# A change to a kernel

A Trainium2 kernel in Tile. Each change is traced through the code before it is run; then its result is given, and at the end why.

## The inputs

From the reference program:

~~~python
D_MODEL = 1024
BATCH = 1
SEQ = 256
DEPTH = 2
GROUP_WIDTH = D_MODEL // 4
N_GROUPS = 5
MIX_WIDTH = N_GROUPS * GROUP_WIDTH
POOL_WINDOWS = (2, 4, 8, 16)
POOL_CH = GROUP_WIDTH // len(POOL_WINDOWS)
CONV_WIDTH = 31
SHORT_CONV_WIDTH = 3
DIFF_HEADS = 4
DIFF_HEAD_DIM = GROUP_WIDTH // (2 * DIFF_HEADS)
MEM_HEADS = 4
MEM_HEAD_DIM = GROUP_WIDTH // MEM_HEADS
N_MEM = 256
Q_BLOCK = 128
PEER_HEADS = 8
PEER_N_KEYS = 128
PEER_N_EXPERTS = PEER_N_KEYS * PEER_N_KEYS
PEER_TOPK = 16
PEER_QUERY_DIM = 256
PEER_HALF = PEER_QUERY_DIM // 2
PEER_CHUNK = 128
EPS = 1e-6
IN_COLS = 10 * GROUP_WIDTH
IN_SPLITS = (GROUP_WIDTH, 3 * GROUP_WIDTH, 6 * GROUP_WIDTH, 9 * GROUP_WIDTH)
CHUNK = 64
N_MIXERS = 2
CONV_WIDTH_2 = 4
D_RNN = D_MODEL
LRU_BLOCKS = 8
LRU_BLOCK_W = D_RNN // LRU_BLOCKS
RG_C = 8.0
GDN_HEAD_DIM = 128
GDN_HEADS = max(4, D_MODEL // GDN_HEAD_DIM)
GDN_DK = GDN_HEAD_DIM
GDN_DV = GDN_HEAD_DIM
GDN_HK = GDN_HEADS * GDN_DK
GDN_HV = GDN_HEADS * GDN_DV
def setup_inputs(seed=0):
    out = dict(first_inputs(seed))
    for name, value in second_inputs(seed + 1).items():
        if name != "x":
            out[name + "_2"] = value
    return out
def setup_inputs(seed=0):
    import zlib
    import numpy as np
    out = dict(_drawn_inputs(seed))
    spreads = {}
    factors = {'conv_ln_g': 4.605,
     'conv_ln_b': 5.542,
     'diff_qk_norm': 3.674,
     'diff_subln': 5.76,
     'mem_norm': 3.932,
     'mem_qk_norm': 4.085,
     'norm_ffn': 7.346,
     'ada_b_2': 2.859,
     'norm_g_2': 7.913,
     'final_g_2': 8.646,
     'lru_conv_b_2': 8.0,
     'lru_gate_b_2': 24.492,
     'gdn_onorm_g_2': 32.459}
    for name, (base, spread) in spreads.items():
        noise = np.random.default_rng([zlib.crc32(name.encode()), seed]).standard_normal(out[name].shape)
        drawn = base * np.exp(spread * noise) if base else spread * noise
        out[name] = jnp.asarray(drawn.astype(out[name].dtype))
    for name, factor in factors.items():
        out[name] = (out[name] * factor).astype(out[name].dtype)
    return out
~~~

## The kernel

This version passes the check below. Parts that the changes do not touch are left out, as marked.

~~~python
import math
from collections import deque
from contextlib import ExitStack, contextmanager
import numpy as np
import concourse.bass as bass
import concourse.tile as tile
from concourse import mybir
F32 = mybir.dt.float32
F32R = mybir.dt.float32r
BF = mybir.dt.bfloat16
I32 = mybir.dt.int32
U32 = mybir.dt.uint32
AF = mybir.ActivationFunctionType
OP = mybir.AluOpType
AX = mybir.AxisListType
PSUM = bass.MemoryType.PSUM
L = 2
T = 256
# ... lines 19 to 45 left out
def pack(inp):
    cols = np.empty((128, NCOLS), np.float32)
    for (k, l), (o, w) in COLS.items():
        a = np.asarray(inp[k])
        a = a[l] if k not in ("c_2",) else a[0]
        if k in ("conv_dw", "sconv_w", "lru_conv_w_2", "gdn_conv_w_2"):
            taps = a.shape[0]
            a = a.reshape(taps, -1, 128).transpose(2, 1, 0)
        elif k in ("diff_qk_norm", "mem_qk_norm"):
            a = np.tile(a, (1, 128 // a.shape[1])).T
# ... lines 56 to 64 left out
def consts():
# ... lines 66 to 74 left out
    alibi = np.stack([-np.float32(2.0 ** (-2.0 * (h + 1))) * dist for h in range(4)], 1).astype(np.float32)
    return pool, alibi
class K:
# ... lines 78 to 86 left out
        self.seq, self.raws, self.tiles = [], deque(), deque()
# ... lines 88 to 101 left out
    def setup(self):
# ... lines 103 to 105 left out
        row = self.ring.tile([128, D], F32, name="raw", bufs=RAW)
# ... lines 107 to 120 left out
        for n in range(2):
            self.mm(self.g0[n], self.triu[0:1, :], row[0:1, n * 512:(n + 1) * 512])
# ... lines 123 to 141 left out
                self.tc.tile_pool(name="sm", bufs=2) as self.sm:
# ... lines 143 to 153 left out
    def row(self, k, l=0):
# ... lines 155 to 174 left out
    def spawn(self, g):
        self.bg.append(g)
    def pump(self, n=1):
        for _ in range(n):
# ... lines 179 to 186 left out
    def fill(self):
        self.credit = min(self.credit + self.rate, 2 * self.rate)
        for lane in (self.bg, self.slow):
            for _ in range(len(lane)):
                if self.credit <= 0:
                    return
                g = lane.popleft()
# ... lines 194 to 199 left out
    def drain(self):
        while self.slow:
            self.fill()
        while self.bg:
            self.pump()
    def together(self, gens):
        q = deque(gens)
        while q:
# ... lines 208 to 215 left out
    def step(lane):
        while lane:
            try:
                next(lane[0])
                return
            except StopIteration:
                lane.popleft()
    def ps(self, dt=F32):
        return self.pp.tile([128, 512], dt, name="ps")
    def mm(self, out, lhsT, rhs, start=True, stop=True, skip=False):
        self.nc.tensor.matmul(out, lhsT, rhs, start=start, stop=stop, skip_group_check=skip)
    def mm3(self, out, a, b, start, stop, skip=False):
        self.mm(out, a[0], b[0], start, False, skip)
        self.mm(out, a[0], b[1], False, False, skip)
        self.mm(out, a[1], b[0], False, stop, skip)
    def tr(self, out, in_):
        self.nc.tensor.transpose(out, in_, self.ident)
    def evac(self, out, in_, scale=None, eng=None):
# ... lines 234 to 236 left out
        if eng == "act":
            if scale is None:
                self.nc.scalar.activation(out, in_, AF.Copy)
            else:
                self.nc.scalar.activation(out, in_, AF.Copy, scale=scale)
        elif scale is None:
            self.nc.vector.tensor_copy(out, in_)
        else:
            self.nc.vector.tensor_scalar(out, in_, scale, None, op0=OP.mult)
    def split(self, x, h, l, low="vector", later=None, dve=False):
        if dve:
            self.nc.vector.tensor_copy(h, x)
        else:
            self.nc.scalar.activation(h, x, AF.Copy)
# ... lines 251 to 258 left out
    def advance(self, ahead=2, later=None, dve=False):
        n = len(self.seq)
        later = self.later if later is None else later
        while self.parted < min(n, self.used + ahead):
# ... lines 263 to 270 left out
    def load(self, upto):
        while self.loaded < upto:
# ... lines 273 to 279 left out
    def clear(self, l):
# ... lines 281 to 284 left out
        src = zero[:, None, :].to_broadcast([128, 4, 256])
# ... lines 286 to 313 left out
    def gemm_T(self, xT, arr, i):
        v = self.ps().rearrange("p (j t) -> p j t", j=2)
        for j in range(2):
# ... lines 317 to 321 left out
            for n, (k, x) in enumerate(pairs):
                self.mm(v[:, j, :], w[0][:, k, :], x[:, k, :], k == 0 and x is xT[0], False)
                if n % 4 == 3:
                    self.tick()
            for k in range(8):
                self.mm(v[:, j, :], w[1][:, k, :], xT[0][:, k, :], False, k == 7)
# ... lines 328 to 330 left out
    def gemm_tok(self, xT, arr, i):
        v = self.ps().rearrange("p (c n) -> p c n", c=2)
        for kh in range(2):
            w = [t.rearrange("p (k n) -> p k n", n=256) for t in self.weight(arr, i + kh)]
            for p, x in ((0, xT[0]), (0, xT[1]), (1, xT[0])):
                for c in range(2):
                    for k in range(4):
                        self.mm(v[:, c, :], x[:, 4 * kh + k, c * 128:(c + 1) * 128], w[p][:, k, :],
# ... lines 339 to 341 left out
    def wide(self, zT, order, arr, slots=None):
        acc = [[self.ps() for n in range(2)] for c in range(2)]
        last = len(order) - 1
        def mm(o, c, n, w, p, z):
            for k in range(2):
                b = order[o] if slots is None else slots[order[o]]
                self.mm(acc[c][n], z[:, 2 * b + k, c * 128:(c + 1) * 128],
                        w[p].rearrange("p (k n) -> p k n", n=512)[:, k, :],
                        o + k + p == 0 and z is zT[0], o == last and k == 1 and p == 1)
        def wait(o):
            while self.ready is not None and order[o] not in self.ready:
                self.tick()
        three = ((0, zT[0]), (0, zT[1]), (1, zT[0]))
        for o in range(last):
            wait(o)
            for n in range(2):
                w = self.weight(arr, 2 * o + n)
                for p, z in three:
                    for c in range(2):
                        mm(o, c, n, w, p, z)
# ... lines 362 to 364 left out
        def tail():
            for c in range(2):
                for n in range(2):
                    for p, z in three:
                        mm(last, c, n, w[n], p, z)
# ... lines 370 to 375 left out
    def absorb(self, c, n):
        acc, gate = self.acc
        s = slice(n * 512, (n + 1) * 512)
# ... lines 379 to 385 left out
    def enter(self, xs, g, out, shift=None, between=None):
        nc = self.nc
        ss = [self.tp.tile([128, 5], F32, name="abq") for c in range(2)]
        half = [slice(n * 512, (n + 1) * 512) for n in range(2)]
# ... lines 390 to 392 left out
        def square(c, n):
            q = ss[c]
            nc.scalar.activation(junk, self.x[:, c, half[n]], AF.Square, accum_out=q[:, n:n + 1])
            if shift is not None:
                nc.gpsimd.tensor_mul(xs[:, c, half[n]], self.x[:, c, half[n]], g[:, half[n]])
            if n:
                nc.scalar.activation(q[:, 3:4], q[:, 1:2], AF.Sqrt, bias=q[:, 2:3], scale=1.0 / D)
        def bias(c):
            nc.vector.tensor_scalar(ss[c][:, 2:3], ss[c][:, 0:1], 1.0 / D, EPS, op0=OP.mult, op1=OP.add)
        def scale(c, ns=(0, 1)):
            rs = ss[c][:, 4:5]
            if 0 in ns:
                nc.vector.reciprocal(rs, ss[c][:, 3:4])
# ... lines 406 to 419 left out
        def chain():
# ... lines 421 to 424 left out
            bias(0)
# ... lines 426 to 429 left out
            scale(0, [0])
            yield
            add(1, 1)
            bias(1)
            square(1, 1)
            scale(0, [1])
# ... lines 436 to 440 left out
            while calls[0] < 7:
                yield
            scale(1)
# ... lines 444 to 446 left out
        with self.ordered("DVE", "Activation", "PE", "Pool"):
            if between is None:
                for _ in chain():
# ... lines 450 to 453 left out
                for _ in t1:
# ... lines 455 to 458 left out
            else:
# ... lines 460 to 474 left out
                while todo or low:
# ... lines 476 to 479 left out
    def rsqrt(self, ss, n, shape, name, pool=None):
        pool = pool or self.sm
        sd = pool.tile(shape, F32, name=name + "s")
        self.nc.scalar.activation(sd, ss, AF.Sqrt, bias=self.eps, scale=1.0 / n)
        rs = pool.tile(shape, F32, name=name + "r")
        self.nc.vector.reciprocal(rs, sd)
        return rs
    def rsq(self, ss, n, shape, name, pool=None):
        v = self.nc.vector
        m, y, t = [(pool or self.sm).tile(shape, F32, name=name + k) for k in "myt"]
# ... lines 490 to 503 left out
    def rms(self, x, n, name, junk):
        ss = self.sm.tile([128, 2], F32, name=name + "q")
        self.nc.scalar.activation(junk[:, 0, :n], x[:, 0, :], AF.Square, accum_out=ss[:, 0:1])
        self.nc.vector.scalar_tensor_tensor(junk[:, 1, :n], x[:, 1, :], 1.0, x[:, 1, :], op0=OP.mult, op1=OP.mult,
                                            accum_out=ss[:, 1:2])
# ... lines 509 to 511 left out
    def turn(self, xs, c, out, later=None, src=None):
        cs = slice(c * 128, (c + 1) * 128)
        for k4 in range(0, 8, 4):
            ps = self.ps()
            for k in range(4):
                self.tr(ps[:, k * 128:(k + 1) * 128], xs[:, c if src is None else src, (k4 + k) * 128:(k4 + k + 1) * 128])
            self.split(ps.rearrange("p (k t) -> p k t", k=4), out[0][:, k4:k4 + 4, cs], out[1][:, k4:k4 + 4, cs],
                       later=later)
            yield
    def bank(self):
        while self.live >= self.limit:
# ... lines 523 to 530 stand in the diff
        return t
    def headnorm(self, y, nh, hd, col, out, name):
        nc = self.nc
        n = 2 * nh
        v = y.rearrange("p c (h d) -> p (c h) d", d=hd)
        sq = self.wk.tile([128, n, hd], F32, name="sq" + name, bufs=1)
        nc.scalar.activation(sq, v, AF.Square)
        yield
        yield
        ss = self.sm.tile([128, n], F32, name="hs" + name)
        nc.vector.tensor_reduce(ss, sq, axis=AX.X, op=OP.add)
        yield 0.6
        rs = yield from self.rsq(ss, hd, [128, n], "hr" + name)
        nc.vector.tensor_mul(v, v, rs[:, :, None].to_broadcast([128, n, hd]))
        yield 0.6
        for _ in range(HWAIT[self.layer]):
            yield
        pt = yield from self.bank()
        for j in range(2):
            for c in range(2):
                self.tr(pt[:, j * T + c * 128:j * T + (c + 1) * 128], y[:, c, j * 128:(j + 1) * 128])
        yield
        nc.scalar.activation(out.rearrange("p j t -> p (j t)"), pt, AF.Copy, scale=col)
        self.free()
# ... lines 555 to 558 left out
    def slot(self, g):
        while ZSLOT[g] and not self.mdone:
            yield
        return 2 * ZSLOT[g]
    def mem_prep(self, l):
# ... lines 564 to 573 left out
        for c in range(2):
# ... lines 575 to 577 left out
            for _ in range(MWAIT):
                yield
            ss = self.tp.tile([128, 3], F32, name="abq")
            for n in range(2):
                junk = self.ps()
                nc.scalar.activation(junk, m[:, n * 512:(n + 1) * 512], AF.Square, accum_out=ss[:, n:n + 1])
# ... lines 584 to 592 left out
    def into_z(self, l, g, ps):
# ... lines 594 to 596 left out
        for j in range(2):
            self.nc.scalar.activation(zh[:, j, :], ps[:, j, :], AF.Copy, scale=gc[:, j:j + 1])
        yield
        for j in range(2):
            self.nc.vector.scalar_tensor_tensor(zl[:, j, :], ps[:, j, :], gc[:, j:j + 1], zh[:, j, :],
                                                op0=OP.mult, op1=OP.subtract)
        self.ready.add(g)
        yield 0.8
    def finish_tok(self, l, g, y):
        ss = self.sm.tile([128, 2], F32, name=f"ftq{g}")
        junk = self.wk.tile([128, 2, 256], F32, name=f"fsq{g}", bufs=1)
        for c in range(2):
            self.nc.scalar.activation(junk[:, c, :], y[:, c, :], AF.Square, accum_out=ss[:, c:c + 1])
# ... lines 610 to 614 left out
        ps = yield from self.bank()
        p = ps.rearrange("p (j t) -> p j t", j=2)
        for j in range(2):
            for c in range(2):
                self.tr(p[:, j, c * 128:(c + 1) * 128], y[:, c, j * 128:(j + 1) * 128])
        yield
        yield from self.into_z(l, g, p)
        self.free()
    def spread_rms(self, sq, name):
        ps = yield from self.bank()
        for c in range(2):
            for j in range(2):
                self.mm(ps[:, c:c + 1], sq[:, j, c * 128:(c + 1) * 128], self.ones, j == 0, j == 1)
        yield
        rs = yield from self.rsq(ps[:, 0:2], 256, [128, 2], name)
        self.free()
        bc = yield from self.bank()
        for c in range(2):
            self.mm(bc[:, c * 128:(c + 1) * 128], rs[:, c:c + 1].to_broadcast([128, 128]), self.ident)
        yield
        return bc
    def finish_T(self, l, g, y):
# ... lines 637 to 646 left out
        self.free()
# ... lines 648 to 652 left out
    def conv_mixer(self, l, gate, a, pw):
        nc = self.nc
        nc.scalar.activation(gate, gate, AF.Tanh, scale=0.5)
# ... lines 656 to 676 left out
        mu = yield from self.bank()
        for j in range(2):
            self.mm(mu[:, :T], mean, h[:, j, :], j == 0, j == 1)
        yield
        yield
        nc.vector.tensor_sub(h, h, mu[:, None, :T].to_broadcast([128, 2, T]))
        self.free()
# ... lines 684 to 694 left out
        nc.vector.tensor_mul(h, h, bc[:, None, :T].to_broadcast([128, 2, T]))
        self.free()
        yield 0.8
        for j in range(2):
            nc.scalar.activation(gate[:, j, :], h[:, j, :], AF.Tanh, bias=lgb[:, 2 + j:3 + j], scale=lgb[:, j:j + 1])
# ... lines 700 to 705 left out
        y = yield from self.bank()
        for j in range(2):
            for k in range(2):
                self.mm(y[:, j * T:(j + 1) * T], pw[:, k, j * 128:(j + 1) * 128], h[:, k, :], k == 0, k == 1)
# ... lines 710 to 712 left out
        self.free()
# ... lines 714 to 735 left out
    def pool_mixer(self, l, u, bd, poolm):
        yield
        pd = self.wk.tile([128, 2, T], F32, name="pd", bufs=1)
        ps = yield from self.bank()
        for j in range(2):
            for g in range(2):
                for c in range(2):
                    self.mm(ps[g * 64:(g + 1) * 64, j * T:(j + 1) * T], u[:, c, (2 * j + g) * 64:(2 * j + g + 1) * 64],
# ... lines 744 to 750 left out
        for j in range(2):
            self.mm(ps[:, j * T:(j + 1) * T], bd[:, j, :], pd[:, j, :])
# ... lines 753 to 756 left out
        self.free()
        yield
        yield from self.finish_T(l, 0, u)
    def lam(self, l):
        nc = self.nc
        lp = self.rowload("diff_lambda", l).rearrange("p (a b d) -> p a b d", a=2, b=2)
        pr = self.sm.tile([128, 2, 32], F32, name="lpr")
        self.tc.keep_in_program_order(nc.vector.tensor_mul(pr, lp[:, :, 0, :], lp[:, :, 1, :]))
        s = self.sm.tile([128, 2], F32, name="lps")
        nc.vector.tensor_reduce(s, pr, axis=AX.X, op=OP.add)
        e = self.sm.tile([128, 2], F32, name="lpe")
        self.tc.keep_in_program_order(nc.scalar.activation(e, s, AF.Exp))
        o = self.xp.tile([128, 1], F32, name="lam")
# ... lines 770 to 825 stand in the diff
            yield
        sq = self.wk.tile([128, 2, 256], F32, name="fsq2", bufs=1)
        o = V["o"]
        nc.scalar.activation(sq, o, AF.Square)
        yield
        yield
        ss = self.sm.tile([128, 8], F32, name="dss")
        nc.vector.tensor_reduce(ss, sq.rearrange("p c (h d) -> p (c h) d", d=64), axis=AX.X, op=OP.add)
        yield 0.6
        rs = yield from self.rsq(ss, 64, [128, 8], "dsr")
        nc.vector.tensor_scalar(rs, rs, 1.0 - (0.8 - 0.6 * math.exp(-0.3 * l)), None, op0=OP.mult)
        ov = o.rearrange("p c (h d) -> p (c h) d", d=64)
        nc.vector.tensor_mul(ov, ov, rs[:, :, None].to_broadcast([128, 8, 64]))
        yield 0.6
        nc.vector.tensor_mul(ov, ov, V["sub"][:, None, :].to_broadcast([128, 8, 64]))
        yield 0.6
        yield from self.finish_tok(l, 2, o)
    def mem_lane(self, units, lane, V):
        nc = self.nc
# ... lines 845 to 867 stand in the diff
            yield
        r = self.sm.tile([128, 8], F32, name="mr")
        nc.vector.reciprocal(r, V["sum"])
        yv = V["o"].rearrange("p c (h d) -> p (c h) d", d=64)
        nc.vector.tensor_mul(yv, yv, r[:, :, None].to_broadcast([128, 8, 64]))
        yield 0.7
        yield from self.finish_tok(l, 4, V["o"])
    def normed(self, V, key, y, nh, hd, col, name):
        out = self.wk.tile([128, 2, T], F32, name="T" + name, bufs=1)
        yield from self.headnorm(y, nh, hd, col, out, name)
        V[key] = out
# ... lines 879 to 884 left out
    def mixing(self, l):
# ... lines 886 to 889 left out
        self.limit, self.live, self.ready = BANKS, 0, set()
        xs = self.xp.tile([128, 2, D], F32, name="xs")
        xT = self.parts("xT")
        alibi = self.xp.tile([128, 2, 4, T], F32, name="alibi")
# ... lines 894 to 896 left out
        M, V = {"n": 0}, {"n": 0, "alibi": alibi}
        mk = []
        def keys():
            while not self.mready:
                self.tick()
            mk.append(self.kept(self.gemm_tok(self.mT, f"w_mem_kv{l}", 0), "mk"))
        def memory():
            self.spawn(self.normed(M, "k", mk[0], *mn, mq[:, 1:2], "mk"))
            M["v"] = self.kept(self.gemm_tok(self.mT, f"w_mem_kv{l}", 2), "mv")
            self.mdone = True
        def both():
            keys()
            memory()
        self.enter(xs, self.rowload("norm_mix", l) if l else self.g0, xT, None, both if l else None)
        nc.sync.dma_start(pw, A["conv_pw"][l].rearrange("(k p) n -> p k n", p=128))
        V["sub"] = self.rowload("diff_subln", l)
        nc.gpsimd.memset(bd, 0.0)
        for g in range(2):
            nc.sync.dma_start(bd[g * 64:(g + 1) * 64, :, g * 64:(g + 1) * 64],
                              A["pool_w"][l].rearrange("(j g) c d -> g c j d", g=2)[g])
# ... lines 917 to 923 stand in the diff
            if not l:
                self.spawn(self.mem_prep(l))
            V["lam"] = self.lam(l)
            gate = self.kept(self.gemm_T(xT, w, 0), "cgate")
            a = self.kept(self.gemm_T(xT, w, 2), "ca")
            self.spawn(self.conv_mixer(l, gate, a, pw))
            nc.sync.dma_start(alibi, A["alibi"].rearrange("(c p) g t -> p c g t", p=128))
            self.spawn(self.normed(V, "q", self.kept(self.gemm_tok(xT, w, 4), "dq"), *dn, dq[:, 0:1], "dq"))
            self.spawn(self.normed(V, "k", self.kept(self.gemm_tok(xT, w, 6), "dk"), *dn, dq[:, 1:2], "dk"))
            V["v"] = self.kept(self.gemm_tok(xT, w, 8), "dv")
            for i in range(2):
                self.spawn(self.diff_lane(units[i::2], f"d{i}", V))
            self.spawn(self.diff_end(l, V))
            self.spawn(self.normed(M, "q", self.kept(self.gemm_tok(xT, w, 10), "mq"), *mn, mq[:, 0:1], "mq"))
            if not l:
# ... lines 939 to 945 stand in the diff
            cg = self.kept(self.gemm_T(xT, w, 12), "scg")
            h = self.kept(self.gemm_T(xT, w, 14), "sh")
            self.spawn(self.sconv_mixer(l, cg, h, self.kept(self.gemm_T(xT, w, 16), "sbg")))
            self.spawn(self.pool_mixer(l, self.kept(self.gemm_tok(xT, w, 18), "pu"), bd, poolm))
            self.limit = WBANKS
            while self.live > WBANKS:
                self.tick()
            self.acc = self.wide(self.zT, ZORDER, f"w_out{l}", ZSLOT), None
        self.drain()
        self.tick, self.ready = self.pump, None
# ... lines 956 to 962 left out
    def outer(self, dst, a):
        o = 0
        for r0, r1, n in ((0, 1, 16), (1, 2, 8), (2, 4, 5), (4, 8, 3), (8, 16, 1)):
            m = r1 - r0
            d = dst[:, :, o:o + m * n].rearrange("p a (m n) -> p a m n", n=n)
            self.nc.vector.tensor_tensor(d, a[:, :, 0, r0:r1, None].to_broadcast([128, 2, m, n]),
                                         a[:, :, 1, None, 0:n].to_broadcast([128, 2, m, n]), op=OP.add)
            o += m * n
    def route(self, s, at, val):
        nc, sm = self.nc, self.sm
# ... lines 973 to 991 left out
        nc.vector.tensor_tensor(oh, pf[:, :, None].to_broadcast([128, 16, 54]),
                                self.iota[:, None, 0:54].to_broadcast([128, 16, 54]), op=OP.is_equal)
        yield
        nc.scalar.activation(best[:, 0:16], best[:, 0:16], AF.Exp, bias=best[:, 16:17], accum_out=best[:, 17:18])
        nc.vector.tensor_mul(oh, oh, cand[:, 1, None, :].to_broadcast([128, 16, 54]))
        yield
        nc.vector.tensor_reduce(af, oh, axis=AX.X, op=OP.add)
        nc.vector.reciprocal(best[:, 17:18], best[:, 17:18])
# ... lines 1000 to 1002 left out
    def slots(self, at, val, ix):
        nc, sm = self.nc, self.sm
        w = sm.tile([128, 16, 54], F32, name="oh", bufs=1).rearrange("p a b -> p (a b)")
        f = w[:, :256].rearrange("p (j n) -> p j n", j=2)
        for j, n in enumerate((14, 7)):
            i = w[:, 256 + 128 * j:384 + 128 * j].bitcast(U32)
            nc.vector.tensor_scalar(i, at, n, 127, op0=OP.logical_shift_right, op1=OP.bitwise_and)
            nc.scalar.activation(f[:, j, :], i, AF.Copy)
            yield
        ps = self.ps()
        for j, x in enumerate((f[:, 0, :], f[:, 1, :], val)):
            self.tr(ps[:, j * 128:(j + 1) * 128], x)
        for j in range(3):
            nc.scalar.activation(ix[j], ps[:, j * 128:(j + 1) * 128], AF.Copy)
# ... lines 1017 to 1021 left out
    def peer(self, l):
# ... lines 1023 to 1037 left out
        with tc.tile_pool(name="vp", bufs=2) as self.wk, tc.tile_pool(name="xv", bufs=1) as self.xp:
            self.spawn(self.adas() if l else self.mem_prep(1))
# ... lines 1040 to 1042 left out
    def experts(self, l, xT, big, skT, sc0, sc1):
        nc, sm = self.nc, self.sm
# ... lines 1045 to 1048 left out
        def scores(h, q_):
            qT = big[:, 120 + h % 4 * 2:122 + h % 4 * 2, :]
            nc.scalar.activation(qT, q_, AF.Copy)
            yield
            ps = self.ps().rearrange("p (c n) -> p c n", c=2)
            for c in range(2):
                for j in range(2):
                    self.mm(ps[:, c, j * 128:(j + 1) * 128], qT[:, j, c * 128:(c + 1) * 128], skT[:, 2 * h + j, :])
            yield
            nc.scalar.activation(sc0[:, h].rearrange("p j k -> p (j k)"), ps[:, 1, :], AF.Copy)
            s = big[:, 104 + h, :]
            nc.scalar.activation(s, ps[:, 0, :], AF.Copy)
# ... lines 1061 to 1063 left out
        def routing():
# ... lines 1065 to 1069 left out
            for h in range(H):
                while len(heads) <= h:
                    yield
                at = sm.tile([128, 16], U32, name="at", bufs=H)
# ... lines 1074 to 1080 left out
            for h in range(H):
                if h < H - 1:
                    load(h + 1)
                k = slice(16 * h, 16 * h + 16)
# ... lines 1085 to 1087 left out
        def scatter():
            i1T, i2T, gT = ix
            held, done = deque(), deque()
            def hots(g):
                o2, o1 = [sm.tile([128, 4, 128], F32, name=n) for n in ("o2", "o1")]
                for q in range(4):
                    t = slice(4 * g + q, 4 * g + q + 1)
# ... lines 1095 to 1097 left out
            def sums():
                g, o1, o2 = held.popleft()
                ps = self.ps().rearrange("p (q n) -> p q n", q=4)
                for q in range(4):
                    self.mm(ps[:, q, :], o2[:, q, :], o1[:, q, :])
                done.append((g, ps))
            def into():
# ... lines 1105 to 1108 left out
                if e < 128:
                    nc.scalar.activation(v[:, e:, :], ps[:, e:, :], AF.Copy)
# ... lines 1111 to 1113 left out
            while not routed:
# ... lines 1115 to 1123 left out
            while held or done:
# ... lines 1125 to 1139 left out
        def tick():
# ... lines 1141 to 1144 left out
            while evac:
# ... lines 1146 to 1163 left out
        while rt or sct:
# ... lines 1165 to 1174 left out
    def v_pass(self, l, big):
# ... lines 1176 to 1178 left out
        def mm(e, ch, cl, w, c, ns=range(2)):
            cs = slice(c * 128, (c + 1) * 128)
            for x, p in ((ch, 0), (cl, 0), (ch, 1)):
                for n in ns:
                    self.mm(acc[c][n], x[:, cs], w[p][:, n * 512:(n + 1) * 512],
                            e == 0 and x is ch and not p, e == 127 and p == 1)
# ... lines 1185 to 1195 left out
        for e in range(128):
# ... lines 1197 to 1200 left out
            if e < END[l]:
                for c in range(2):
                    mm(e, ch, cl, w, c)
# ... lines 1204 to 1207 left out
        def tail():
# ... lines 1209 to 1213 left out
            with self.ordered("PE"):
                for t, c, n in order:
                    mm(*t, c, [n])
# ... lines 1217 to 1222 left out
    def ada(self, i):
# ... lines 1224 to 1228 left out
        tiles = deque()
# ... lines 1230 to 1237 left out
        for n in range(3):
# ... lines 1239 to 1251 left out
            for m in range(2):
                s = slice(m * 512, (m + 1) * 512)
# ... lines 1254 to 1259 left out
                self.mm(ps[0:1, :], self.ones, acc[:, s])
# ... lines 1261 to 1265 left out
    def softplus(self, out, u, shape, name):
        nc, sm = self.nc, self.sm
        e = sm.tile(shape, F32, name=name + "e")
        nc.scalar.activation(e, u, AF.Abs)
        nc.scalar.activation(e, e, AF.Exp, scale=-1.0)
        z = sm.tile(shape, F32, name=name + "z")
# ... lines 1272 to 1274 left out
        nc.vector.reciprocal(z, z)
        nc.vector.tensor_mul(z, z, e)
        z2 = sm.tile(shape, F32, name=name + "y")
        nc.vector.tensor_mul(z2, z, z)
        p = sm.tile(shape, F32, name=name + "p")
# ... lines 1280 to 1301 left out
    def lru(self):
        nc, A, xp, wk = self.nc, self.A, self.xp, self.wk
        self.rate = LTICK
        self.limit, self.live, self.ready = LBANKS, 0, set()
# ... lines 1306 to 1331 left out
        def half(m):
# ... lines 1333 to 1335 left out
            for j in range(4):
                while ("x", 2 * m + j // 2) not in done or (m and "exp" not in done):
                    yield
                b = b0 + j
                ps = yield from self.bank()
                for k in range(2):
                    self.mm(ps[:, k * T:(k + 1) * T], gw[:, k, b, :], xb[:, b, :])
                yield
                yield
                nc.scalar.activation(rg[:, j, :], ps[:, 0:T], AF.Sigmoid, bias=gb[:, b:b + 1])
                nc.scalar.activation(ig[:, j, :], ps[:, T:], AF.Tanh, bias=gh[:, b:b + 1], scale=0.5)
                self.free()
# ... lines 1348 to 1350 left out
            for i in range(2):
                s = slice(2 * i, 2 * i + 2)
                nc.vector.scalar_tensor_tensor(xv[:, s], ig[:, s], 1.0, xv[:, s], op0=OP.add, op1=OP.mult)
                yield 0.7
            while "decay" not in done:
# ... lines 1356 to 1358 left out
            for j in range(4):
                b = b0 + j
                nc.scalar.activation(a[:, j, :], rg[:, j, :], AF.Exp, scale=sp[:, b:b + 1])
                nc.scalar.activation(th[:, j, :], rg[:, j, :], AF.Tanh, scale=sh[:, b:b + 1])
                yield
            nc.scalar.activation(th, th, AF.Sqrt, scale=0.25)
# ... lines 1365 to 1368 left out
            for i in range(2):
                s = slice(2 * i, 2 * i + 2)
# ... lines 1371 to 1378 left out
                while ("z", n) not in done:
                    yield
                ts = slice(2 * n, 2 * n + 2)
# ... lines 1382 to 1387 left out
        self.spawn(decay())
        for n in range(4):
            ps = self.gemm_T(hT, "lru_in", 2 * n)
            self.spawn(conv(n, self.taps(ps, cw[:, 8 * n:8 * n + 8], cb[:, 2 * n:2 * n + 2], LFIRST)))
            if n % 2:
                self.spawn(half(n // 2))
        for n in range(4):
            ps = self.gemm_T(hT, "lru_in", 8 + 2 * n)
            t = wk.tile([128, 2, T], F32, name="lth")
            nc.scalar.activation(t, ps, AF.Tanh, scale=0.5)
            nc.vector.scalar_tensor_tensor(zs[:, 2 * n:2 * n + 2, :], t, 1.0, ps, op0=OP.add, op1=OP.mult)
            done.add(("z", n))
        self.limit = 4
        while self.live > 4:
# ... lines 1402 to 1409 left out
    def taps(self, ps, w, bias=None, first="act"):
# ... lines 1411 to 1413 left out
        nc.scalar.activation(p[:, :, 3:], ps, AF.Copy)
        def rest(out):
            for j in range(2):
                b = 0.0 if bias is None else bias[:, j:j + 1]
                s = w[:, 4 * j + 3:4 * j + 4]
                if first == "act":
                    nc.scalar.activation(out[:, j, :], p[:, j, 3:], AF.Identity, scale=s, bias=b)
# ... lines 1421 to 1430 left out
    def twice_silu(self, out, y, name):
        t = self.wk.tile(list(y.shape), F32, name=name)
        self.nc.scalar.activation(t, y, AF.Tanh, scale=0.5)
# ... lines 1434 to 1437 left out
    def gdn(self):
        nc, A, xp, wk, sm = self.nc, self.A, self.xp, self.wk, self.sm
        self.rate = GTICK
        self.limit, self.live, self.ready = GBANKS, 0, set()
# ... lines 1442 to 1445 left out
        quads = [slice(32 * a, 32 * a + 32) for a in range(4)]
# ... lines 1447 to 1460 left out
        at = [xp.tile([128, D], F32, name="gat0"), xp.tile([128, D], F32, name="gat")]
# ... lines 1462 to 1464 left out
        V = {}
        done = set()
        def consts():
# ... lines 1468 to 1477 left out
            pin(nc.scalar.activation(strilr, stril, AF.Copy))
            pin(nc.scalar.activation(identr, self.ident, AF.Copy))
            nc.vector.tensor_scalar(negr, stril[:, None, :].to_broadcast([128, 4, 128]), -32768.0, None, op0=OP.mult)
        def q4(ap):
            return ap.rearrange("p (q n) -> p q n", q=4)
        def col4(t):
            return t[:, :, None].to_broadcast([128, 4, 128])
        def tokens():
# ... lines 1486 to 1489 left out
            pab = yield from self.bank()
# ... lines 1491 to 1495 left out
            nc.scalar.activation(abT, pab[0:16, :T], AF.Copy)
# ... lines 1497 to 1505 left out
            for c in range(2):
                nc.vector.tensor_add(u[:, c, :], ab[c][:, 0:8], dtb)
                nc.scalar.activation(beta[:, c, :], ab[c][:, 8:16], AF.Tanh, scale=0.5)
            self.free()
# ... lines 1510 to 1514 left out
            nc.scalar.activation(ea, alog, AF.Exp)
            yield
            nc.vector.tensor_scalar(ea, ea, -1.0, None, op0=OP.mult)
            nc.vector.tensor_mul(g, g, ea[:, None, :].to_broadcast([128, 2, 8]))
            for _ in range(TWAIT):
# ... lines 1520 to 1522 left out
            pg = yield from self.bank()
            for c in range(2):
                self.mm(pg[:, c * 8:c * 8 + 8], self.triu, g[:, c, :])
            self.mm(pg[:, 16:24], stril, g[:, 0, :])
# ... lines 1527 to 1529 left out
            nc.scalar.activation(eg, pg[:, 0:24].rearrange("p (a b) -> p a b", b=8), AF.Exp)
            self.free()
# ... lines 1532 to 1538 left out
        def qk(which, n, conv):
# ... lines 1540 to 1545 left out
            for _ in range(QWAIT):
                yield
            if hg not in nb:
                nb[hg] = None
                nb[hg] = yield from self.bank()
            while nb[hg] is None:
                yield
            for j in range(2):
                r = quads[2 * which + j]
                nc.tensor.matmul(nb[hg][r, :T], sel[:, n % 2, :], y[:, j, :], start=(hg, which) not in once,
                                 stop=(hg, which) in once, tile_position=(0, r.start))
# ... lines 1557 to 1559 left out
        def norms(hg):
            while squares[hg] < 8:
                yield
            ps = nb[hg]
            hs = slice(4 * hg, 4 * hg + 4)
            ss = wk.tile([128, T], F32, name="gss", bufs=1)
            nc.scalar.activation(ss, ps[:, :T], AF.Copy)
            yield
            yield
            for c in range(2):
                self.tr(ps[:, T + c * 128:T + (c + 1) * 128], ss[:, c * 128:(c + 1) * 128])
# ... lines 1571 to 1574 left out
            self.free()
# ... lines 1576 to 1579 left out
            nc.vector.reciprocal(V["nk", hg], y[:, :, 0, :])
# ... lines 1581 to 1583 left out
            while "tokens" not in done:
                yield
            nc.vector.tensor_mul(V["brk", hg], V["beta"][:, :, hs], V["rk", hg])
            dk = xp.tile([128, 4], F32, name=f"gdk{hg}")
            nc.vector.tensor_mul(dk, V["rk", hg][:, 0, :], V["eg"][:, 2, hs])
            yield 0.2
            done.add(("norms", hg))
            for c in range(2):
                self.spawn(inverse(hg, c))
            pt = yield from self.bank()
            for q in range(4):
                self.tr(pt[:, q * 128:(q + 1) * 128], kq[:, 4 * hg + q, 0, 0:128])
# ... lines 1596 to 1601 left out
            self.free()
            done.add(("kd", hg))
        def vals(n, conv):
# ... lines 1605 to 1607 left out
            pt = yield from self.bank()
            for j in range(2):
                for c in range(2):
                    self.tr(pt[:, j * T + c * 128:j * T + (c + 1) * 128], y[:, j, c * 128:(c + 1) * 128])
# ... lines 1612 to 1623 left out
        def inverse(hg, c):
            cs, hs = slice(c * 128, (c + 1) * 128), slice(4 * hg, 4 * hg + 4)
# ... lines 1626 to 1671 left out
            for lev in range(1, 5):
# ... lines 1673 to 1678 left out
                for q in range(4):
                    for r in quads:
                        nc.tensor.matmul(pp[r, 0, q, :], mt[r, q, r], even(Xd[r, q:q + 1, :]), start=True, stop=True,
                                         tile_position=(r.start, r.start))
# ... lines 1683 to 1687 left out
                for q in range(4):
                    for r in quads:
                        nc.tensor.matmul(pp[r, 1, q, :], XTd[r, q, :], P[r, q, :], start=True, stop=True,
                                         tile_position=(r.start, r.start))
# ... lines 1692 to 1698 left out
            X = wk.tile([64, 4, 64], F32, name="gX")
# ... lines 1700 to 1707 left out
            for a in (0, 64):
                lo, hi = slice(a, a + 32), slice(a + 32, a + 64)
                for q in range(4):
                    nc.tensor.matmul(pp[hi, 0, q, :], mt[lo, q, hi], Xd[lo, q, :], start=True, stop=True,
                                     tile_position=(a, a + 32))
# ... lines 1713 to 1719 left out
            for a in (0, 64):
                lo, hi = slice(a, a + 32), slice(a + 32, a + 64)
                for q in range(4):
                    if not a:
                        nc.tensor.matmul(pp[hi, 1, q, :], XTd[hi, q, :], P[hi, q, :], start=True, stop=True,
                                         tile_position=(a + 32, a + 32))
                    nc.tensor.matmul(pp[lo, 1, q, :], P[hi, q, :], XTd[hi, q, :], start=True, stop=True,
                                     tile_position=(a + 32, a))
# ... lines 1728 to 1806 left out
        def ends(hg, c):
            while heads[hg, c] < 4 or "z" not in done:
                yield
            hs = slice(4 * hg, 4 * hg + 4)
# ... lines 1811 to 1858 left out
        self.limit = 4
# ... lines 1860 to 1864 left out
    def final(self, out):
# ... lines 1866 to 1882 left out
        def scale(c):
# ... lines 1884 to 1983 left out
def layout(inputs):
    inp = {k: np.asarray(v) for k, v in inputs.items()}
    cols, rows = pack(inp)
    pool, alibi = consts()
# ... lines 1988 to 2023 left out
~~~

## The check

Each version is built for the chip and then run in the instruction-level simulator with its race detector on. The run must end, and the outputs must be finite and agree with the reference within bounds. A version can fail by a data race, a semaphore race, a deadlock, NaN or inf, wrong values, a read of memory that it has not written, or a refusal by the build. The simulator fills memory that was never written with NaN and refuses most reads of bytes that still belong to an earlier tile. Tile gives a tile its slot at its first write; tiles of one tag take their slots in the order in which the code first writes them, while other ready work may be reordered; a deadlock over slots is found when the kernel is built.

## Change 1, to the kernel above

~~~diff
--- before.py
+++ after.py
@@ -523,8 +523,13 @@
             yield
         self.live += 1
         return self.ps()
-    def free(self):
-        self.live -= 1
+    def banks(self, n):
+        while self.live + n > self.limit:
+            yield
+        self.live += n
+        return [self.ps() for _ in range(n)]
+    def free(self, n=1):
+        self.live -= n
     def kept(self, ps, name, eng="act"):
         t = self.wk.tile([128, 2, 256], F32, name=name, bufs=1)
         self.evac(t, ps, eng=eng)
@@ -770,56 +775,66 @@
         nc.vector.tensor_sub(o, e[:, 0:1], e[:, 1:2])
         nc.vector.tensor_scalar(o, o, 0.8 - 0.6 * math.exp(-0.3 * l), None, op0=OP.add)
         return o
-    def attend(self, ps, a, v, h, o, lane):
-        for k in range(2):
-            self.tr(ps[:, k * 128:(k + 1) * 128], a[:, k * 128:(k + 1) * 128])
-        yield
-        yield
-        aT = self.wk.tile([128, T], F32, name="aT" + lane, bufs=1)
-        self.nc.scalar.activation(aT, ps[:, :T], AF.Copy)
-        yield
-        yield
-        for k in range(2):
-            self.mm(ps[:, T:T + 64], aT[:, k * 128:(k + 1) * 128], v[:, k, h * 64:(h + 1) * 64], k == 0, k == 1)
-        yield
-        yield
-        self.nc.vector.tensor_copy(o[:, h * 64:(h + 1) * 64], ps[:, T:T + 64])
-        self.free()
-        yield 0.15
+    def attend(self, ps, a, v, h0, o, lane):
+        n = a.shape[1]
+        for h in range(n):
+            for k in range(2):
+                i = 2 * (h % 2) + k
+                self.tr(ps[h // 2][:, i * 128:(i + 1) * 128], a[:, h, k * 128:(k + 1) * 128])
+            if h % 2:
+                yield
+        yield
+        aT = self.wk.tile([128, n, 2, 128], F32, name="aT" + lane, bufs=1)
+        for m in range(n // 2):
+            self.nc.scalar.activation(aT[:, 2 * m:2 * m + 2], ps[m].rearrange("p (h k t) -> p h k t", h=2, k=2), AF.Copy)
+        yield
+        yield
+        out = ps[1 if n == 2 else 0]
+        for h in range(n):
+            for k in range(2):
+                self.mm(out[:, h * 64:(h + 1) * 64], aT[:, h, k, :], v[:, k, (h0 + h) * 64:(h0 + h + 1) * 64], k == 0, k == 1)
+        yield
+        yield
+        self.nc.vector.tensor_copy(o[:, h0 * 64:(h0 + n) * 64], out[:, :n * 64])
+        self.free(2)
+        yield 0.1 * n
     def diff_lane(self, units, lane, V):
         nc = self.nc
         scale = 32.0 ** -0.5
         while "q" not in V or "k" not in V:
             yield
-        for c, h in units:
-            hs = slice(h * 32, (h + 1) * 32)
-            ps = yield from self.bank()
-            pv = ps.rearrange("p (j t) -> p j t", j=2)
-            for j in range(2):
-                nc.tensor.matmul(pv[:, j, :], V["q"][hs, j, c * 128:(c + 1) * 128], V["k"][hs, j, :], start=True,
-                                 stop=True, tile_position=(h * 32, 0))
-            yield
-            yield
-            s = self.wk.tile([128, 2, T], F32, name="ds" + lane, bufs=1)
-            nc.vector.scalar_tensor_tensor(s, pv, scale, V["alibi"][:, c, h, None, :].to_broadcast([128, 2, T]),
-                                           op0=OP.mult, op1=OP.add)
-            yield 0.7
-            t = self.sm.tile([128, 6], F32, name="dt" + lane)
-            nc.vector.tensor_reduce(t[:, 0:2], s, axis=AX.X, op=OP.max, negate=True)
-            yield 0.6
-            for j in range(2):
-                nc.scalar.activation(s[:, j, :], s[:, j, :], AF.Exp, bias=t[:, j:j + 1], accum_out=t[:, 2 + j:3 + j])
-            yield
-            yield
-            nc.vector.reciprocal(t[:, 4:6], t[:, 2:4])
-            yield 0.1
-            nc.vector.tensor_scalar(s[:, 1, :], s[:, 1, :], t[:, 5:6], V["lam"], op0=OP.mult, op1=OP.mult)
-            yield 0.3
-            a = self.wk.tile([128, T], F32, name="da" + lane, bufs=1)
-            nc.vector.scalar_tensor_tensor(a, s[:, 0, :], t[:, 4:5], s[:, 1, :], op0=OP.mult, op1=OP.subtract)
-            yield 0.4
-            yield from self.attend(ps, a, V["v"], h, V["o"][:, c, :], lane)
-            V["n"] += 1
+        for c, h0 in units:
+            ps = yield from self.banks(2)
+            pv = [p.rearrange("p (j t) -> p j t", j=2) for p in ps]
+            for i in range(2):
+                hs = slice((h0 + i) * 32, (h0 + i + 1) * 32)
+                for j in range(2):
+                    nc.tensor.matmul(pv[i][:, j, :], V["q"][hs, j, c * 128:(c + 1) * 128], V["k"][hs, j, :], start=True,
+                                     stop=True, tile_position=(hs.start, 0))
+                yield
+            yield
+            s = self.wk.tile([128, 2, 2, T], F32, name="ds" + lane, bufs=1)
+            t = self.sm.tile([128, 2, 6], F32, name="dt" + lane)
+            for i in range(2):
+                nc.vector.scalar_tensor_tensor(s[:, i], pv[i], scale,
+                                               V["alibi"][:, c, h0 + i, None, :].to_broadcast([128, 2, T]),
+                                               op0=OP.mult, op1=OP.add)
+                yield 0.7
+                nc.vector.tensor_reduce(t[:, i, 0:2], s[:, i], axis=AX.X, op=OP.max, negate=True)
+                yield 0.6
+                for j in range(2):
+                    nc.scalar.activation(s[:, i, j, :], s[:, i, j, :], AF.Exp, bias=t[:, i, j:j + 1],
+                                         accum_out=t[:, i, 2 + j:3 + j])
+            yield
+            for i in range(2):
+                yield
+                nc.vector.reciprocal(t[:, i, 4:6], t[:, i, 2:4])
+                nc.vector.tensor_scalar(s[:, i, 1, :], s[:, i, 1, :], t[:, i, 5:6], V["lam"], op0=OP.mult, op1=OP.mult)
+                nc.vector.scalar_tensor_tensor(s[:, i, 0, :], s[:, i, 0, :], t[:, i, 4:5], s[:, i, 1, :],
+                                               op0=OP.mult, op1=OP.subtract)
+                yield 0.8
+            yield from self.attend(ps, s[:, :, 0, :], V["v"], h0, V["o"][:, c, :], lane)
+            V["n"] += 2
     def diff_end(self, l, V):
         nc = self.nc
         while V["n"] < 8:
@@ -845,23 +860,30 @@
         scale = 64.0 ** -0.5
         while "q" not in V or "k" not in V:
             yield
-        for c, h in units:
-            j, hs = h // 2, slice((h % 2) * 64, (h % 2) * 64 + 64)
-            ps = yield from self.bank()
-            self.mm(ps[:, :T], V["q"][hs, j, c * 128:(c + 1) * 128], V["k"][hs, j, :])
-            yield
-            yield
-            mx = self.sm.tile([128, 1], F32, name="mmx" + lane)
-            nc.vector.tensor_reduce(mx, ps[:, :T], axis=AX.X, op=OP.max, negate=True)
-            nc.vector.tensor_scalar(mx, mx, scale, None, op0=OP.mult)
-            yield 0.4
-            a = self.wk.tile([128, T], F32, name="da" + lane, bufs=1)
-            i = c * 4 + h
-            nc.scalar.activation(a, ps[:, :T], AF.Exp, bias=mx, scale=scale, accum_out=V["sum"][:, i:i + 1])
-            yield
-            yield
-            yield from self.attend(ps, a, V["v"], h, V["o"][:, c, :], lane)
-            V["n"] += 1
+        for c in units:
+            ps = yield from self.banks(2)
+            for h in range(4):
+                j, hs = h // 2, slice((h % 2) * 64, (h % 2) * 64 + 64)
+                self.mm(ps[j][:, (h % 2) * T:(h % 2 + 1) * T], V["q"][hs, j, c * 128:(c + 1) * 128], V["k"][hs, j, :])
+                if h % 2:
+                    yield
+            yield
+            mx = self.sm.tile([128, 4], F32, name="mmx" + lane)
+            a = self.wk.tile([128, 4, T], F32, name="da" + lane, bufs=1)
+            for j in range(2):
+                m = mx[:, 2 * j:2 * j + 2]
+                nc.vector.tensor_reduce(m, ps[j].rearrange("p (h t) -> p h t", h=2), axis=AX.X, op=OP.max, negate=True)
+                nc.vector.tensor_scalar(m, m, scale, None, op0=OP.mult)
+                yield 0.8
+                for h in (2 * j, 2 * j + 1):
+                    i = c * 4 + h
+                    nc.scalar.activation(a[:, h, :], ps[j][:, (h % 2) * T:(h % 2 + 1) * T], AF.Exp, bias=mx[:, h:h + 1],
+                                         scale=scale, accum_out=V["sum"][:, i:i + 1])
+            yield
+            yield
+            yield
+            yield from self.attend(ps, a, V["v"], 0, V["o"][:, c, :], lane)
+            V["n"] += 4
     def mem_end(self, l, V):
         nc = self.nc
         while V["n"] < 8:
@@ -917,7 +939,7 @@
         M["sum"] = self.sm.tile([128, 8], F32, name="msm", bufs=1)
         M["o"] = self.wk.tile([128, 2, 256], F32, name="mo", bufs=1)
         V["o"] = self.wk.tile([128, 2, 256], F32, name="do", bufs=1)
-        units = [(c, h) for c in range(2) for h in range(4)]
+        units = [(c, h) for c in range(2) for h in (0, 2)]
         w = f"w_in{l}"
         self.tick = self.fill
         with self.ordered(*MPIN):
@@ -939,7 +961,7 @@
                 keys()
                 memory()
             for i in range(2):
-                self.spawn(self.mem_lane(units[i::2], f"m{i}", M))
+                self.spawn(self.mem_lane([i], f"m{i}", M))
             self.spawn(self.mem_end(l, M))
             poolm = self.xp.tile([128, 2, D], F32, name="xs").rearrange("p c (g t) -> p c g t", g=4)
             nc.sync.dma_start(poolm, A["poolm"].rearrange("(c p) g t -> p c g t", p=128))
~~~

### Trace

1. The hunks in order.
- `banks(n)` is new, and `free(n)` takes a count; both move `self.live` against `self.limit` and draw tiles of PSUM tag "ps".
- `attend` takes two banks and n heads; `aT` grows to [128, n, 2, 128]; the output bank is `ps[1 if n == 2 else 0]`; it ends with `free(2)`.
- `diff_lane` handles heads h0 and h0+1 with one bank each; `s` becomes [128, 2, 2, T], `t` becomes [128, 2, 6]; tag "da"+lane goes, and the result is written into `s[:, i, 0, :]`.
- `mem_lane` handles four heads in two banks; `mx` is [128, 4], `a` is [128, 4, T].
- `units` becomes (0,0), (0,2), (1,0), (1,2).
- Each `mem_lane` gets `[i]`.

2. Do the counters still reach their targets? Lane d0 takes `units[0::2]` = (0,0), (1,0), and d1 takes (0,2), (1,2). Four trips of `V["n"] += 2` give 8, which ends `while V["n"] < 8`. Two memory lanes with one trip of `+= 4` give 8. Each `banks(2)` is paired with the one `self.free(2)` in `attend`, so `live` returns to its earlier value.

3. Can `banks(2)` starve? It loops on `self.live + n > self.limit` and takes both banks at once, so no lane holds one bank while waiting for a second. The peak of `live` never exceeds `limit`. The values of BANKS and WBANKS and the size of pool `pp` are left out. With a limit of 2 or more the loop ends once single holders free. One side effect: both tiles count at `banks`, while the second gets its slot only at its first write, one `yield` later, with other "ps" tiles possibly written between. That reorders the first writes but does not raise the count of live tiles.

4. Score matmuls in `diff_lane`. For h0 = 0, i = 0 uses `hs` = 0:32 with `tile_position=(0, 0)` into `pv[0]`, and i = 1 uses 32:64 with (32, 0) into `pv[1]`. For h0 = 2 the rows are 64:96 and 96:128. Both j writes of one bank come from one row tile, columns 0:256 and 256:512, each with `start=True, stop=True`, so nothing accumulates. The two row tiles write two different banks. No conflict arises here.

5. The softmax in `diff_lane`. `s[:, i]` is written by `scalar_tensor_tensor` from `pv[i]`, with one PSUM input and the alibi index `h0 + i` in 0..3. `t[:, i, 0:2]` is written by the reduce, `t[:, i, 2:4]` by `accum_out`, and `t[:, i, 4:6]` by the reciprocal, each before its read. The last operation has output `s[:, i, 0, :]` equal to its first input exactly, and the second input `s[:, i, 1, :]` is disjoint, so there is no partial overlap. Both pointer scalars are fp32. The arithmetic equals the old `a`.

6. `attend` with n = 2. `a` is `s[:, :, 0, :]`, shape [128, 2, 256]. Head 0 transposes into `ps[0]` columns 0:128 and 128:256, head 1 into 256:384 and 384:512. The copy `aT[:, 0:2]` reads the whole bank as (h, k, t), which matches `i = 2 * (h % 2) + k`. The output goes to `ps[1]` columns 0:64 and 64:128. Group h = 0 stops at k = 1 before group h = 1 starts. The Trainium skill, "PSUM — Partial Sum Buffer", states that a first matmul clears written-bits and not data, so the finished columns 0:64 survive. `v` columns `(h0 + h) * 64` and `o[:, h0 * 64:(h0 + n) * 64]` give 128:256 for h0 = 2, inside 256. These matmuls use all 128 rows, while the earlier write to `ps[1]` used 32 rows; the chain through `s`, the transposes and `aT` lies between them as data dependencies.

7. `attend` with n = 4. Heads 0 and 1 fill `ps[0]`, heads 2 and 3 fill `ps[1]`; two copies fill `aT[:, 0:2]` and `aT[:, 2:4]`. The output `ps[0][:, :256]` is written by matmuls that read `aT`, which the copy out of `ps[0]` wrote. Every byte of `aT` is written before it is read, and `M["o"][:, c, 0:256]` is covered.

8. Score matmuls in `mem_lane`, run by hand.
- h = 0: j = 0, `hs` = 0:64, output `ps[0][:, 0:256]`.
- h = 1: j = 0, `hs` = 64:128, output `ps[0][:, 256:512]`.
- h = 2: j = 1, `hs` = 0:64, output `ps[1][:, 0:256]`.
- h = 3: j = 1, `hs` = 64:128, output `ps[1][:, 256:512]`.

The Trainium skill, "TensorE: Matmul & The Clock Gate", states that the row tile follows the start partition of `lhsT` and `rhs`, and that matmuls in distinct row groups run at the same time, starting about 4 ns apart. So h = 0 sits at row 0 and h = 1 at row 64. The `yield` comes only under `if h % 2`, so the two are issued back to back. Both write all 128 partitions, hence all four quadrants, of the same bank.

9. Does anything order h = 1 after the completion of h = 0? Their output columns are disjoint, h = 1 reads nothing that h = 0 writes, and no other engine stands between them. Tile gives two TensorE instructions queue order only, which does not suffice across row tiles; `self.ordered` fixes at most order of issue. Matmuls start and complete in program order, yet they overlap in flight. The Trainium skill, "PSUM — Partial Sum Buffer", states that two writes from different row tiles of one tiling mode into one bank and quadrant raise a collision, with error 1004 at four or more fp32 columns; here each writes 256. The old loop took one bank per head, so this pair is new. It is a PSUM bank conflict, repeated by h = 2 and h = 3 in `ps[1]`, in both lanes and both layers.

10. The rest of `mem_lane`. `mx[:, 2j:2j+2]` receives the negated maximum of each head from the (h, t) view, scaled before use as bias. `V["sum"]` index `c * 4 + h` covers 0..7. VectorE and ScalarE read the same bank, ordered through `mx`.

11. SBUF growth per partition. A diff lane moves from 2 + 1 + 1 KiB to 4 + 2 KiB, plus 2 KiB. A memory lane moves from 1 + 1 KiB to 4 + 4 KiB, plus 6 KiB. The total is 16 KiB more. The other pools are left out, so the sum against the limit cannot be formed; a refusal for space would come first but is only possible.

12. Weighing. The values, indices and counters hold. The same-bank writes from row tiles 0 and 64 in `mem_lane` stand unordered on every schedule, and are met at the first memory-attention trip of layer 0. The space growth and the slot order rest on unseen lines and rank below. The version is expected to fail with a PSUM bank conflict reported as a data race.

Verdict before the run: it fails with a data race (chance of passing: 12 in 100).

### Result

The version failed with a data race.

~~~text
PsumBankConflict: PSUM bank conflict (core 0): PE WRITE(ps_1450) and the earlier PE WRITE(ps_1450) both use PSUM bank 3, partitions 0-31, and nothing orders them: the earlier instruction is PE instruction #699 and engine PE is only synchronized with PE instructions through #696. PSUM collision: two Tensor Engine matmuls from different row tiles (stationary operands at SBUF partitions 0 and 64, tiling mode 64x128) write the same PSUM bank quadrant (partitions 0-127 and 0-127) without ordering. The PE array runs different row tiles of one tiling mode concurrently; on trn2 this is NRT error 1004 (PSUM_COLLISION) at 4 or more fp32 columns per matmul and silently wrong sums at 1-2 columns.
Prior Instruction I-1452 :  PE Matmult out=[dt.float32@ps_1450_set:[[512, 128], [1, 256]]] in=[dt.float32@Tmk_872_set:[[512, 64], [1, 256]], dt.float32@Tmq_765_set:[[512, 64], [1, 128]]] start_tensor_calc=True stop_tensor_calc=True tile_size=(64, 128) tile_position=(0, 0) 
Current Instruction I-1453 :  PE Matmult out=[dt.float32@ps_1450_set+256:[[512, 128], [1, 256]]] in=[dt.float32@Tmk_872_set+32768:[[512, 64], [1, 256]], dt.float32@Tmq_765_set+32768:[[512, 64], [1, 128]]] start_tensor_calc=True stop_tensor_calc=True tile_size=(64, 128) tile_position=(64, 0)  update:S[PE_49]+=2
~~~

## Trying a fix

Steps 8 and 9 found this fault. The prior I-1452 at tile_position (0, 0) is `h` = 0 and the current I-1453 at (64, 0), offset 256, is `h` = 1, both in `ps_1450`. The repair needs one bank per row tile, `h % 2`, with every reader following.

~~~diff
--- before.py
+++ after.py
@@ -865,5 +865,5 @@
             for h in range(4):
                 j, hs = h // 2, slice((h % 2) * 64, (h % 2) * 64 + 64)
-                self.mm(ps[j][:, (h % 2) * T:(h % 2 + 1) * T], V["q"][hs, j, c * 128:(c + 1) * 128], V["k"][hs, j, :])
+                self.mm(ps[h % 2][:, j * T:(j + 1) * T], V["q"][hs, j, c * 128:(c + 1) * 128], V["k"][hs, j, :])
                 if h % 2:
                     yield
@@ -876,7 +876,8 @@
                 nc.vector.tensor_scalar(m, m, scale, None, op0=OP.mult)
                 yield 0.8
-                for h in (2 * j, 2 * j + 1):
+                for k in range(2):
+                    h = 2 * k + j
                     i = c * 4 + h
-                    nc.scalar.activation(a[:, h, :], ps[j][:, (h % 2) * T:(h % 2 + 1) * T], AF.Exp, bias=mx[:, h:h + 1],
+                    nc.scalar.activation(a[:, h, :], ps[j][:, k * T:(k + 1) * T], AF.Exp, bias=m[:, k:k + 1],
                                          scale=scale, accum_out=V["sum"][:, i:i + 1])
             yield
~~~

Heads 0 and 2 now write `ps[0]` from row 0, heads 1 and 3 write `ps[1]` from row 64, so no bank mixes row tiles. Maxima, biases and exponentials follow that layout, while `a` keeps head order for `attend` and `V["sum"]` for `mem_end`. Its transposes wait for the exponentials that emptied the banks. Tile sizes and `live` are unchanged, and the build had already passed. A later race that the first stop hid remains the main risk, and is small. Chance of passing: 85 in 100.

The patched version passed the check.

The run confirms that one row tile per bank in the score matmuls cures the fault; the patched version was not run on a chip. "The repair needs one bank per row tile" is too strong: the rule concerns unordered writes, so a wait for the first matmul before the second would also meet it. "so no bank mixes row tiles" holds for the scores only: `attend` later writes the same banks from all 128 rows, ordered through `a` and `aT`. Nothing of the change is given up, though `ps[0]` is now complete only after `h` = 2. No hunk was tested alone.

## Why change 1 failed

The rule comes from the message and the page that step 9 cites: two row tiles of one tiling mode may not write one bank and quadrant unordered, and disjoint columns do not help. The earlier loop was protected by `self.bank()`, one bank per head.

A chip would be harmed: the message gives error 1004 from four fp32 columns, and each matmul here writes 256 (not run).

The trace in hindsight. Steps 8 and 9 decided it, by the real cause.

Step 1 says that `banks` and `free` both move `self.live` against `self.limit` and draw tiles. Only `banks` does; `free` lowers `self.live`, without looking at the limit, and draws nothing. Step 3 says `live` "never exceeds `limit`". That holds when banks are granted; after `self.limit = WBANKS` the code loops on `self.live > WBANKS`, so `live` can stand above the new limit. Step 7 says the output matmuls read what the copy out of `ps[0]` wrote. That holds for heads 0 and 1; heads 2 and 3 read `aT[:, 2:4]`, which the copy out of `ps[1]` wrote.

Steps 3 and 11 rested on left-out values. The 16 KiB recounts as 2 × 2 + 2 × 6 for the tiles of `self.wk`; step 11 leaves out the small growth of `t` and `mx` in `self.sm`. The build accepted it, and the patched version passed with the same tiles and `banks(2)`, which settles space and slots.

The second pair, heads 2 and 3 in `ps[1]`, was not reported before the run stopped, and the patched version removes it. Layer 0 in step 12 is likely; the message names no layer.

To carry over. When a change packs several matmul outputs into one PSUM bank, list for each matmul the start partition of its operands beside the bank and the 32-partition quadrants it writes. Matmuls from different row tiles of one tiling mode that write one bank and quadrant need an order between them, even at disjoint columns; without one, they need different banks or different quadrants.
